# A change to a kernel

A Trainium2 kernel in Tile. Each change is traced through the code before it is run; then its result is given, and at the end why.

## The inputs

From the reference program:

~~~python
D_MODEL = 1024
BATCH = 1
SEQ = 1024
DEPTH = 1
PLE_DIM = 256
NORM_EPS = 1e-6
S5_WIDTH = 512
S5_GROUP = 16
S5_GROUPS = S5_WIDTH // S5_GROUP
S5_STATE = 64
S5_DT_MIN = 1e-3
S5_DT_MAX = 1e-1
LRU_WIDTH = 1280
LRU_HEADS = 10
LRU_HEAD_DIM = LRU_WIDTH // LRU_HEADS
LRU_C = 8.0
CONV_WIDTH = 4
IN_SPLITS = (
    S5_WIDTH,
    2 * S5_WIDTH,
    2 * S5_WIDTH + LRU_WIDTH,
    2 * S5_WIDTH + 2 * LRU_WIDTH,
    2 * S5_WIDTH + 2 * LRU_WIDTH + D_MODEL,
)
IN_COLS = 2 * S5_WIDTH + 2 * LRU_WIDTH + 2 * D_MODEL
kernel_name = 'hybrid_s5_rglru_gated_parallel'
~~~

The reference program's inputs, by name, type and shape:

~~~text
x: float32 [1, 1024, 1024]
p: float32 [1, 1, 1024, 256]
g_pre: float32 [1, 1024]
w_in: float32 [1, 1024, 5632]
s5_a_re: float32 [1, 32, 64]
s5_a_im: float32 [1, 32, 64]
s5_log_dt: float32 [1, 32]
s5_b_re: float32 [1, 32, 64, 16]
s5_b_im: float32 [1, 32, 64, 16]
s5_c_re: float32 [1, 32, 16, 64]
s5_c_im: float32 [1, 32, 16, 64]
s5_d: float32 [1, 512]
w_glu: float32 [1, 512, 1024]
w_bs: float32 [1, 512, 1024]
conv_w: float32 [1, 4, 1280]
conv_b: float32 [1, 1280]
lru_w_a: float32 [1, 10, 128, 128]
lru_b_a: float32 [1, 1280]
lru_w_x: float32 [1, 10, 128, 128]
lru_b_x: float32 [1, 1280]
lru_lambda: float32 [1, 1280]
w_bl: float32 [1, 1280, 1024]
w_out: float32 [1, 1024, 1024]
g_post: float32 [1, 1024]
w_ple: float32 [1, 256, 1024]
w_ple_gate: float32 [1, 1024, 1024]
~~~

## The kernel

This version passes the check below. Parts that the changes do not touch are left out, as marked.

~~~python
import math
from contextlib import ExitStack
import concourse.bass as bass
import concourse.tile as tile
from concourse import mybir
from concourse._compat import with_exitstack
from concourse.masks import make_identity
F32 = mybir.dt.float32
F32R = mybir.dt.float32r
I32 = mybir.dt.int32
AF = mybir.ActivationFunctionType
ALU = mybir.AluOpType
PSUM = bass.MemoryType.PSUM
DRAM = bass.MemoryType.DRAM
P = 128
NT = 1024
HT = 512
ND = 8
NS = 4
NL = 10
EPS = 1e-6
MAGIC = 12582912.0
LOG2E = 1.4426950408889634
LN2_HI = 0.693359375
LN2_LO = -2.12194440e-4
TWO_PI = (6.28125, 0.0019340515136718750, 1.2552365660667419e-06, -4.6957524e-10)
# ... lines 27 to 33 stand in the diff
        first = len(blocks)
        blocks.extend(names)
        return (first, len(names))
    def cut(c):
        for o in range(0, c[1], 4):
            quads.append(("plain", c, o, min(4, c[1] - o)))
    def col(name, m, ks):
        return [(name, k, m) for k in ks]
# ... lines 42 to 66 stand in the diff
                pairs("w_glu", [(4 + j, j) for j in js], NS)
        if d == 0:
            for ks in (range(0, 4), range(4, 8), range(8, 10)):
                plain(col("w_bl", 0, ks) + col("w_bl", 1, ks))
        elif d > 1:
            for ks in (range(0, 8), range(8, 10)):
                plain(col("w_bl", d, ks))
    for d in range(0, ND, 4):
        pairs("w_bs", [(d, d + 1), (d + 2, d + 3)], NS)
    def outs(m, ks):
        cut(chunk(col("w_out", m, ks) + col("w_out", m + 2, ks)))
# ... lines 78 to 80 left out
    for m in range(0, ND, 2):
        c0, c1 = (chunk(col("w_out", m + i, range(ND))) for i in range(2))
        quads.extend((part, c0, c1, 4) for part in ("O2", "S3", "S1", "O4" if m else "S4"))
    for m, ks in ((1, hi), (5, hi), (4, hi)):
        outs(m, ks)
    cs = [chunk(col("w_ple_gate", m, range(ND))) for m in range(ND)]
    for h in range(2):
        if not h:
            for ks in (lo, hi):
                cut(chunk(col("w_ple_gate", 0, ks) + col("w_ple_gate", 1, ks)))
        for c in cs[0 if h else 2:]:
# ... lines 92 to 98 stand in the diff
    def __init__(self, ctx, tc, src):
        self.nc = tc.nc
        self.src = src
        self.rawp = ctx.enter_context(tc.tile_pool(name="wraw", bufs=self.RAW))
        self.tmp = ctx.enter_context(tc.tile_pool(name="wtmp", bufs=1))
        self.ring = ctx.enter_context(tc.tile_pool(name="wring", bufs=self.RING))
        self.raws = {}
        self.live = [[], []]
        self.loads = 0
        self.fetched = 0
        self.ready = []
        self.done = []
# ... lines 111 to 113 left out
    def load(self, c):
        if c[1] == 2:
            t = self.tmp.tile([P, 2 * P], F32, tag="rawg", name=f"wraw{self.loads}")
        else:
            t = self.rawp.tile([P, 8 * P], F32, tag="raw", name=f"wraw{self.loads}")
        self.loads += 1
        self.nc.sync.dma_start(t[:, :c[1] * P], self.src[:, c[0] * P:(c[0] + c[1]) * P])
        return t
    def fetch(self, upto):
        while self.fetched <= min(upto, len(QUADS) - 1):
            q = QUADS[self.fetched]
            need = 2 if q[0] in FIRST else 1 if q[0] == "plain" and q[2] == 0 else 0
            small = need == 1 and q[1][1] == 2
# ... lines 127 to 139 stand in the diff
        while len(self.ready) <= min(upto, len(QUADS) - 1):
            i = len(self.ready)
            self.fetch(i)
            q = QUADS[i]
            s = self.sums
            if q[0] == "O2" and len(self.done) < i:
                return
            def add(name, a, b, op, into=None):
                if into is None:
                    s[name] = self.tmp.tile([P, HT], F32, tag=name, name=f"w{name}_{i}")
                else:
                    s[name] = s[into]
# ... lines 152 to 161 stand in the diff
                add("S1", "A21", "A22", ALU.add)
                add("S2", "S1", "A11", ALU.subtract)
            if q[0] in ("S4", "O4"):
                add("S4", "A12", "S2", ALU.subtract, "S2")
            if q[0] == "S3":
                add("S3", "A11", "A21", ALU.subtract, "A21")
            self.ready.append((s[q[0].replace("O", "S")], 4))
    def make(self, upto):
        nc = self.nc
        while len(self.done) <= min(upto, len(QUADS) - 1):
            i = len(self.done)
            self.sum(i)
            src, n = self.ready[i]
# ... lines 175 to 177 left out
            nc.scalar.activation(hi, src, AF.Copy)
            self.owed.append((i, lo, src, hi))
            self.done.append(t)
    def lows(self, upto):
        while self.owed and self.owed[0][0] <= upto:
            _, lo, src, hi = self.owed.pop(0)
            self.nc.vector.tensor_tensor(lo, src, hi.bitcast(F32), ALU.subtract)
    def next(self):
        self.make(self.pos)
        self.lows(self.pos)
        t = self.done[self.pos]
        n = QUADS[self.pos][3]
        self.pos += 1
        return [(t[:, 0, b, :], t[:, 1, b, :]) for b in range(n)]
    def ahead(self, held=1):
        n = self.pos + self.RING - 1 - held
        self.make(n)
        self.lows(n - 1)
        self.fetch(n + 8)
        self.sum(n + 2)
@with_exitstack
def tile_hybrid_trunk(
    ctx: ExitStack,
    tc: tile.TileContext,
    x: bass.AP,
    p: bass.AP,
    w: bass.AP,
    cpar: bass.AP,
    spar: bass.AP,
    out: bass.AP,
):
    nc = tc.nc
# ... lines 210 to 217 stand in the diff
    def page(i, name, dt=F32R):
        return page_pool[i].tile([P, 2 * NT], dt, tag=f"pg{i}", name=name)
    ple_d = dram.tile([ND, P, NT], F32, name="ple_d")
    sgl_d = dram.tile([ND, P, NT], F32, name="sgl_d")
# ... lines 222 to 228 stand in the diff
        t = const.tile(shape, dt, name=name)
        if value is not None:
            V.memset(t, value)
        return t
    ones = cst([P, P], "ones", 1.0)
    ident = cst([P, P], "ident")
    make_identity(nc, ident)
    halfpi = cst([P, 1], "halfpi", math.pi / 2)
    cp_t = cst([P, sum(n for _, n in CPAR)], "cp_t")
    sp8 = cst([P, NL], "sp8")
    nsp8 = cst([P, NL], "nsp8")
# ... lines 240 to 244 left out
    gpre, gpost, conv_w, conv_b, b_a, b_x = (
        cp[n] for n in ("g_pre", "g_post", "conv_w", "conv_b", "b_a", "b_x"))
    HALF = [slice(0, HT), slice(HT, NT)]
    def split(hi, lo, src, eng=None):
        S.activation(hi, src, AF.Copy)
        (eng or V).tensor_tensor(lo, src, hi.bitcast(F32), ALU.subtract)
    def three(ps, wb, xb, start, stop, more=False):
        (wh, wl), (xh, xl) = wb, xb
        T.matmul(ps, wh, xh, start=start, stop=False, skip_group_check=more)
        T.matmul(ps, wh, xl, start=False, stop=False, skip_group_check=more)
# ... lines 255 to 260 stand in the diff
            if next(g, bg) is bg:
                bg.remove(g)
    def drain():
        while bg:
            tick()
    def plain(nk, rhs, name, halves=(0, 1), wblocks=None):
        ps = {h: bank(f"ps_{name}_{h}") for h in halves}
        k = 0
        while k < nk:
            if wblocks is None:
                W.ahead()
            for wb in (wblocks or W.next()):
                for h in halves:
                    three(ps[h], wb, rhs(k, h), k == 0, k == nk - 1)
                k += 1
# ... lines 276 to 283 stand in the diff
                wb += W.next()
            n = len(wb) // 2
            for k in range(k0, k0 + n):
                pre(k)
                if k % 2 == 0:
                    W.ahead(2)
                for t in range(2):
                    for h in range(2):
# ... lines 292 to 298 stand in the diff
            q = W.next()
            for i in rng:
                for k in range(kh):
                    three(banks[i], q[i * kh + k], ops[op](k), start and k == 0, k == kh - 1, not start)
            tick()
        def banks(n):
# ... lines 305 to 312 stand in the diff
        ys = banks("Y")
        run("T2", ys, True)
        for i in rng:
            V.tensor_tensor(u2[i], u2[i], ys[i], ALU.add)
        post()
        run("B21", xs, False)
        for i in rng:
# ... lines 320 to 327 stand in the diff
            for i in rng:
                V.tensor_tensor(c22[i], c22[i] if n else u2[i], bs[i], ALU.add)
                if n:
                    done(i, "22", c22[i])
            post()
        for n, (_, bs, which, op) in enumerate(mid):
            run(op, bs, False)
            for i in rng:
                c = dest(i, which)
                c = u2[i] if n and c is None else c
                V.tensor_tensor(c, u2[i], bs[i], ALU.add)
                done(i, which, c)
            post()
    def build_ops(q, ops, lo_eng):
        q11, q12, q21, q22 = q
        split(*ops["B11"], q11, lo_eng())
        split(*ops["B22"], q22, lo_eng())
        yield
        V.tensor_tensor(q11, q12, q11, ALU.subtract)
        V.tensor_tensor(q12, q22, q12, ALU.subtract)
        V.tensor_tensor(q22, q22, q11, ALU.subtract)
        split(*ops["T2"], q22, lo_eng())
        yield
        split(*ops["B21"], q21, lo_eng())
        V.tensor_tensor(q21, q21, q22, ALU.subtract)
        split(*ops["T3"], q12, lo_eng())
        yield
        split(*ops["T1"], q11, lo_eng())
        split(*ops["T4"], q21, lo_eng())
        yield
    def tok_rstd(v, ssq, n, name, res, diag):
        nch = n // P
        ps = px.tile([P, HT], F32, tag="px", name=f"pst_{name}")
# ... lines 361 to 365 left out
        V.tensor_scalar(var, ps[:, :nch], 1.0 / (ND * P), EPS, ALU.mult, ALU.add)
        S.activation(sd, var, AF.Sqrt)
# ... lines 368 to 373 left out
        for h in range(n // HT):
            pb = px.tile([P, HT], F32, tag="px", name=f"psb_{name}_{h}")
# ... lines 376 to 382 left out
            res.append(pb)
        yield
    def pexp(take, src, n):
        x0, kf, q, e, m1 = (take(n) for _ in range(5))
# ... lines 387 to 391 left out
        V.tensor_scalar(kf, kf, MAGIC, None, ALU.subtract)
# ... lines 393 to 407 left out
        V.tensor_scalar(q, sc, 0.5, None, ALU.subtract)
# ... lines 409 to 415 left out
    def weave(*gens):
        gens = list(gens)
        while gens:
            for g in list(gens):
                if next(g, weave) is weave:
                    gens.remove(g)
            yield
# ... lines 423 to 430 stand in the diff
    prob = pctx.enter_context(tc.tile_pool(name="prob", bufs=1))
    pro = pctx.enter_context(tc.tile_pool(name="pro", bufs=1))
    x_half = [pool.tile([P, 4, NT], F32, name=f"xt{i}") for i, pool in enumerate((pro, prob))]
    def xt(k, s=slice(0, NT)):
        return x_half[k // 4][:, k % 4, s]
    def two_rows(i, name, dt=F32):
        return page(i, name, dt).rearrange("p (k n) -> p k n", k=2)
    sdp = two_rows(9, "sdp")
    ssq = sdp[:, 0]
    pf, p_hi, p_lo = two_rows(12, "pf"), two_rows(3, "p_hi", F32R), two_rows(6, "p_lo", F32R)
    sqs = [two_rows(i, f"sqs{i}") for i in (0, 1)]
    ple_sb = [two_rows(i, f"ple_sb{i}") for i in (4, 5, 13, 2)]
    scratch = page(8, "scratch", F32)
    NPAR = sum(n for _, n in SPAR)
    NPT = NPAR - 2048
    pt = scratch[:, :NPT]
    braw = page(7, "braw", F32)
    ET = mybir.EngineType
    ctx.enter_context(tc.manual_schedule(engines={ET.PE, ET.DVE, ET.Activation, ET.Pool}))
# ... lines 450 to 461 left out
    def load_x(ks):
        for k in ks:
            nc.sync.dma_start(xt(k), x[k * P:(k + 1) * P, :])
    W.fetch(0)
    for k in range(2):
        for h in range(2):
            nc.sync.dma_start(pf[:, k, HALF[h]], p[k * P:(k + 1) * P, HALF[h]])
    nc.sync.dma_start(cp_t, cpar)
    nc.sync.dma_start(pt, spar[:, :NPT])
    W.fetch(1)
    load_x(range(0, 3))
    W.fetch(2)
# ... lines 474 to 489 left out
    def s5_params():
# ... lines 491 to 503 left out
        ex1, _ = yield from pexp(take, ex_in, 58)
# ... lines 505 to 547 left out
        kq, sn, cs, cosm = (take(160) for _ in range(4))
# ... lines 549 to 553 left out
        S.activation(sn, ph, AF.Sin, scale=0.5)
        S.activation(cs, ph, AF.Sin, scale=-0.5, bias=halfpi)
# ... lines 556 to 598 left out
        def wide(t, sign):
            if sign:
                s_ = take(32)
                G.tensor_tensor(s_, t, sgn.to_broadcast([P, 32]), ALU.mult)
                t = s_
            return t.unsqueeze(2).to_broadcast([P, 32, 16])
        b1, b2, bt = (g32(braw[:, 512 * j:512 * j + 512]) for j in range(3))
        yield
        zrb, zis = wide(zr, False), wide(zi, True)
        G.tensor_tensor(bb_1, b1, zrb, ALU.mult)
        G.tensor_tensor(bt, b2, zis, ALU.mult)
        G.tensor_tensor(bb_1, bb_1, bt, ALU.subtract)
        yield
        zib, zrs = wide(zi, False), wide(zr, True)
# ... lines 613 to 617 left out
    def prep_steps(n):
        for _ in range(n):
            next(prep, None)
    def prep_exp(n):
        for _ in range(n):
            if not seen:
                seen.extend(["exp"] * (next(prep) == "exp"))
    def prep_until(mark):
        while next(prep, mark) != mark:
            pass
    prep_exp(24)
    def square(k):
        sq = sqs[k % 2][:, k // 2 % 2] if k else ssq
        if k == 1:
            G.tensor_tensor(sq, xt(k), xt(k), ALU.mult)
        else:
            S.activation(sq, xt(k), AF.Square)
        if k:
            for h in range(2) if k == ND - 1 else (slice(None),):
                s = HALF[h] if k == ND - 1 else h
                V.tensor_tensor(ssq[:, s], ssq[:, s], sq[:, s], ALU.add)
                if k < 7:
                    prep_exp(3)
    rb = []
    stats = tok_rstd(pro.tile([P, 4 * ND], F32, name="rs_pre"), ssq, NT, "pre", rb, sdp[:, 1])
    squares = {0: (0,), 1: (1, 2), 2: (3,), 3: (4, 5), 4: (6, 7)}
    for m in range(ND):
        if m % 2 == 0:
            wb = W.next()
# ... lines 647 to 661 stand in the diff
        if m == 3:
            W.fetch(11)
    for _ in stats:
        pass
    hq = {n: [quarter(page(i0 + j, f"h{n}{j}")) for j in range(2)]
          for n, i0 in (("B11", 0), ("B21", 4), ("B12", 10), ("B22", 12))}
    def hplain(k, h):
        hi, lo = hq[f"B{1 + k // 4}{1 + h}"]
        return hi[:, k % 4, :], lo[:, k % 4, :]
    def h_hi(k):
        for h in range(2):
            xs = xt(k, HALF[h])
            V.scalar_tensor_tensor(xs, xs, gpre[:, k:k + 1], rb[h], ALU.mult, ALU.mult)
            S.activation(hplain(k, h)[0], xs, AF.Copy)
    def h_build(k):
        if k == 0:
            h_hi(0)
        elif 0 < k < ND - 1:
            h_hi(k + 1)
        for h in range(2):
            hi, lo = hplain(k, h)
            (G if k in ((4, 7), (0, 2, 3, 4))[h] else V).tensor_tensor(lo, xt(k, HALF[h]), hi.bitcast(F32), ALU.subtract)
        if k <= 0:
            h_hi(k + 1)
        if k == ND - 1:
            prep_until("den")
    def u_out(m, ps, tile):
        for h in range(2):
            up = tile(h).rearrange("p (j k) -> p j k", j=8)
            S.activation(up.rearrange("p j k -> p k j"), ps[h].rearrange("p (k j) -> p k j", j=8), AF.Copy)
# ... lines 692 to 734 stand in the diff
    cc = wk.tile([P, 2, 512], F32, tag="cc", name="cc")
    nc.sync.dma_start(cc, spar[:, NPT + 1024:].rearrange("p (r n) -> p r n", r=2))
    c_1, c_2 = (g32(cc[:, i]) for i in range(2))
    cosv = cosp[:, 32:].rearrange("p (m i) -> p m i", m=8)
    sinv = sinp[:, 32:].rearrange("p (m i) -> p m i", m=8)
    s5 = {}
    def s5_table(hb):
        i0 = 2 * hb
        tt = wk.tile([P, 2, 2, P], F32, tag="tt", name=f"tt{hb}", bufs=2)
        s5["tt", hb] = tt
        sb = wk.tile([P, 2, 2, 64], F32, tag="sb", name=f"sb{hb}")
        V.memset(tt[:, 0, :, 0:1], 1.0)
        V.memset(tt[:, 1, :, 0:1], 0.0)
        for m in range(7):
            n = 1 << m
            er = cosv[:, m + 1, i0:i0 + 2].unsqueeze(1).unsqueeze(3).to_broadcast([P, 2, 2, n])
            ei = sinv[:, m + 1, i0:i0 + 2].unsqueeze(1).unsqueeze(3).to_broadcast([P, 2, 2, n])
            src = tt[:, :, :, 0:n]
            dst = tt[:, :, :, n:2 * n]
            V.tensor_tensor(dst, src, er, ALU.mult)
            V.tensor_tensor(sb[:, :, :, :n], src, ei, ALU.mult)
            V.tensor_tensor(dst[:, 0], dst[:, 0], sb[:, 1, :, :n], ALU.subtract)
            V.tensor_tensor(dst[:, 1], dst[:, 1], sb[:, 0, :, :n], ALU.add)
# ... lines 758 to 761 left out
    def s5_out_weights(hb):
        if hb == 0:
            G.tensor_tensor(cc[:, 0], cc[:, 0], sgn.to_broadcast([P, 512]), ALU.mult)
        ca = wk.tile([P, 4, 9, 16], F32, tag="ca", name=f"ca{hb}", bufs=2)
# ... lines 766 to 771 left out
        G.tensor_tensor(ca, ca, t9, ALU.subtract)
    def s5_main(hb, table, before):
        b, i0, g0 = hb // 2, 2 * hb, 4 * (hb % 2)
        ta = wk.tile([P, 2, 2, P], F32, tag="ta", name=f"ta{hb}")
# ... lines 776 to 796 left out
        ps = px.tile([P, HT], F32, tag="px", name=f"pwin{hb}")
# ... lines 798 to 803 left out
        ps = px.tile([P, HT], F32, tag="px", name=f"pkt{hb}")
# ... lines 805 to 812 left out
        pin = px.tile([P, 2, 2, P], F32, tag="px", name=f"pin{hb}")
# ... lines 814 to 818 left out
        for g2 in range(2):
            for r in range(2):
                S.activation(pq[64 * g2:64 * g2 + 64, r], pin[64 * r:64 * r + 64, :, g2, :], AF.Copy)
# ... lines 822 to 824 left out
        V.tensor_tensor(ta, pq, cosb, ALU.mult)
        V.tensor_tensor(tb, pq, sinb, ALU.mult)
        V.tensor_tensor(q[:, 0], ta[:, 0], tb[:, 1], ALU.add)
        V.tensor_tensor(q[:, 1], ta[:, 1], tb[:, 0], ALU.subtract)
# ... lines 829 to 834 left out
        next(table, None)
        e = P - 1
        V.tensor_tensor(ta, q, cosb, ALU.mult)
# ... lines 838 to 840 left out
        for g2 in range(2):
            s = slice(64 * g2, 64 * g2 + 64)
            V.tensor_tensor(q[:64, :, g2, 1:], ta[s, 0, :, :e], tb[s, 1, :, :e], ALU.subtract)
            V.tensor_tensor(q[64:, :, g2, 1:], ta[s, 1, :, :e], tb[s, 0, :, :e], ALU.add)
        next(table, None)
        yield
        def finish():
            for _ in table:
                pass
            ysb = wk.tile([P, 4, P], F32, tag="ysb", name=f"ysb{hb}")
            ps = px.tile([P, HT], F32, tag="px", name=f"py{hb}")
# ... lines 852 to 856 left out
            S.activation(ysb.rearrange("p g k -> p (g k)"), ps, AF.Gelu_apprx_tanh)
            nc.sync.dma_start(y_d[b][:, :, g0:g0 + 4].rearrange("j c g k -> (j c) g k"), ysb)
        return finish
    def s5_all():
        yield from s5_table(0)
        s5_out_weights(0)
        before = lambda: None
        for hb in range(8):
# ... lines 865 to 968 stand in the diff
        return t, {n: (lambda k, v=v: (v[:, 0, k, :], v[:, 1, k, :])) for n, v in t.items()}
    gops = {}
    gel = []
    def gel_load():
        for i in range(2):
            gel.append(page(i, f"gel{i}", F32).rearrange("p (k j c) -> p k j c", k=2, j=8))
# ... lines 975 to 1026 stand in the diff
              for a in range(4)]
        yield from build_ops(
            gq, {n: [v[:, s].rearrange("p k (c j) -> p k c j", j=8) for s in range(2)] for n, v in gt.items()},
            iter((G, G, V, V, G, V, V)).__next__)
    def ylr(k, h):
        return yl[k][:, 0, HALF[h]], yl[k][:, 1, HALF[h]]
    def bl(ds):
        gs = {}
        for d in ds:
            for h in range(2):
                gs[d, h] = h2.tile([P, HT], F32, tag=f"g{d % 2}{h}", name=f"blg{d}{h}")
                nc.sync.dma_start(gs[d, h], sgl_d[d][:, HALF[h]])
        ps = two(NL, ylr, "bl") if len(ds) > 1 else [plain(NL, ylr, f"bl{ds[0]}")]
        for t, d in enumerate(ds):
            for h in range(2):
                V.tensor_tensor(gs[d, h], gs[d, h], ps[t][h], ALU.mult)
                nc.sync.dma_start(ms_d[d][:, HALF[h]], gs[d, h])
    bg.append(gel_build())
    bl((0, 1))
    bl((2,))
    drain()
    ysf = [page(i, f"ysf{i}", F32).rearrange("p (k n) -> p k n", k=2) for i in range(2)]
    for js, kk in (((0, 2), 0), ((1, 3), 1)):
        for i in range(2):
            nc.sync.dma_start(ysf[i][:, kk, :], sil_d[js[i]])
    et = quarter(page(11, "et", F32))
    ec = [h2.tile([P, HT], F32, tag=f"g0{i}", name=f"ec{i}") for i in range(2)]
    def glu(kk):
        def dest(i, which):
            return {"12": None, "22": ec[i], "21": et[:, 2 + i, :]}[which]
        def done(i, which, v):
            y = ysf[i][:, kk, HALF[int(which[1]) - 1]]
            if which[0] == "1":
                t = et[:, 2 + i, :]
                S.activation(t, v, AF.Sigmoid)
                V.tensor_tensor(y, y, t, ALU.mult)
            if which == "21":
                V.tensor_tensor(y, y, v, ALU.mult)
            elif which == "12":
                V.tensor_tensor(y, y, ec[i], ALU.mult)
        strassen(gops, 2, 2, [et[:, i, :] for i in range(2)], f"E{kk}", dest, done)
    glu(0)
    glu(1)
# ... lines 1070 to 1077 stand in the diff
    bg.append(ys_build())
    for d in range(3, ND):
        bl((d,))
    drain()
    mpg = ((7, 8, 12, 13), (14, 15, 16, 17))
    def quads8(idx, name):
        t = [[quarter(page(idx[2 * s + q], f"{name}{s}{q}")) for q in range(2)] for s in range(2)]
        return lambda s, k: t[s][k // 4][:, k % 4, :]
    mg = {q: quarter(page(i, f"mg{q}", F32)) for q, i in ((11, 3), (21, 4), (12, 5), (22, 6))}
    mop = {}
    def op(name, i):
        mop[name] = [quarter(page(i + s, f"m{name}{s}")) for s in range(2)]
    def lagged(lo, src, hi, eng=None, copy=False):
        if copy:
            V.tensor_copy(hi, src)
        else:
            S.activation(hi, src, AF.Copy)
        late.append((eng or V, lo, src, hi))
        flush(1)
    def flush(n=0):
        while len(late) > n:
            eng, lo, src, hi = late.pop(0)
            eng.tensor_tensor(lo, src, hi.bitcast(F32), ALU.subtract)
    def op_split(name, k, src, copy=False):
        lagged(mop[name][1][:, k, :], src, mop[name][0][:, k, :], V, copy)
    op("B11", 7)
    op("B21", 9)
    gsp = [quarter(page(i, f"gsp{i}", F32)) for i in (0, 11)]
    mlp = quarter(page(1, "mlp", F32))
    ftp = quarter(page(2, "ftp", F32))
    slot = [0, 0]
    todo, late, mls = [], [], []
    def prefetch():
        while len(mls) < min(len(todo), 3):
            _, _, row, h = todo[len(mls)]
            slot[1] += 1
            ml = mlp[:, slot[1] % 4, :]
            nc.sync.dma_start(ml, ms_d[row][:, HALF[h]])
            mls.append(ml)
    def merge(n):
        for _ in range(min(n, len(todo))):
            g, v, row, h = todo.pop(0)
            ml = mls.pop(0)
# ... lines 1121 to 1128 left out
    for d in range(0, ND, 4):
        def dest(i, which, d=d):
            return None if which == "12" else ftp[:, 2 * int(which[1]) - 2 + i, :]
        def done(i, which, v, d=d):
            row, h = d + 2 * i + int(which[0]) - 1, int(which[1]) - 1
            n = slot[0] = slot[0] + 1
            g = gsp[n // 4 % 2][:, n % 4, :]
            nc.sync.dma_start(g, sgs_d[row][:, HALF[h]])
            if which == "11":
                V.tensor_tensor(g, g, v, ALU.mult)
                v = None
            todo.append((g, v, row, h))
            prefetch()
        u2 = [h2.tile([P, HT], F32, tag=f"g{d // 4}{i}", name=f"Fu{i}{d}") for i in range(2)]
# ... lines 1143 to 1146 left out
    def out_ops():
        merge(len(todo))
        yield
        tmp = quarter(page(1, "mtmp", F32))
        op("T2", 12)
        op("T3", 14)
        for k in range(4):
            q11, q12, q22 = (mg[q][:, k, :] for q in (11, 12, 22))
# ... lines 1155 to 1185 left out
    sq = [h2.tile([P, HT], F32, tag=f"g{i}0", name=f"sq{i}") for i in range(2)]
# ... lines 1187 to 1208 left out
        for k, wb in enumerate(W.next()):
            three(ps, wb, (hi[:, k, :], lo[:, k, :]), start and k == 0, k == 3, not start)
        tick()
    xs = [bank(f"oX{p}") for p in range(4)]
# ... lines 1213 to 1224 left out
        ps = bank(f"oY{p_}")
# ... lines 1226 to 1229 left out
        ps = bank(f"oZ{p_}")
        product(ps, "T3", True)
        V.tensor_tensor(c21, u, ps, ALU.add)
        ps = bank(f"oW{p_}")
# ... lines 1234 to 1237 left out
        ps = bank(f"oV{p_}")
# ... lines 1239 to 1241 left out
    drain()
# ... lines 1243 to 1256 left out
        for _ in st:
# ... lines 1258 to 1268 left out
    def gate_half(h, hl):
        def rhs(k, _):
            return hl(0, k), hl(1, k)
# ... lines 1272 to 1281 left out
        for m in range(ND):
            pl = plp[:, m % 4, :]
            nc.sync.dma_start(pl, ple_d[m][:, HALF[h]])
            sb = sbp[:, m % 4, :]
# ... lines 1286 to 1295 left out
            for c in range(2):
                cs = slice(c * HT // 2, (c + 1) * HT // 2)
# ... lines 1298 to 1303 left out
    for name, row in (("T4", 1), ("T4", 3), ("T4", 5), ("T4", 7), ("B21", 4), ("B21", 6)):
        c, ps = mixt(row, 0), bank(f"oV{row}")
# ... lines 1306 to 1309 left out
    drain()
    bg.append(post_half(0))
    gate_half(1, x1hl[1])
    drain()
    gate_half(0, x1hl[0])
def kernel(**inputs):
# ... lines 1316 to 1329 left out
    def stacked(re, im):
        def rows(t):
            return t.transpose(1, 0, 2).reshape(64, 512)
# ... lines 1333 to 1358 left out
    aps = [
        nc.dram_tensor(n, t.shape, mybir.dt.from_np(t.dtype), kind="ExternalInput").ap()
        for n, t in arrays.items()
    ]
    aps.append(nc.dram_tensor("out_t", (NT, NT), F32, kind="ExternalOutput").ap())
# ... lines 1364 to 1367 left out
~~~

## The check

Each version is built for the chip and then run in the instruction-level simulator with its race detector on. The run must end, and the outputs must be finite and agree with the reference within bounds. A version can fail by a data race, a semaphore race, a deadlock, NaN or inf, wrong values, a read of memory that it has not written, or a refusal by the build. The simulator fills memory that was never written with NaN and refuses most reads of bytes that still belong to an earlier tile. Tile gives a tile its slot at its first write; tiles of one tag take their slots in the order in which the code first writes them, while other ready work may be reordered; a deadlock over slots is found when the kernel is built.

## Change 1, to the kernel above

~~~diff
--- before.py
+++ after.py
@@ -27,7 +27,6 @@
 CPAR = (("g_pre", 8), ("g_post", 8), ("lam", 10), ("b_a", 10), ("b_x", 10), ("conv_b", 10), ("conv_w", 40))
 SPAR = (("a_re", 48), ("a_im", 48), ("log_dt", 48), ("d_skip", 32), ("b", 1024), ("c", 1024))
 PARTS = ("A11", "S2", "A12", "S3", "S1", "A22", "S4")
-PARTS_EARLY_12 = ("A11", "S2", "A12", "S1", "S3", "S4", "A22")
 def weight_plan():
     blocks, quads = [], []
     def chunk(names):
@@ -42,25 +41,31 @@
     def plain(names):
         for o in range(0, len(names), 8):
             cut(chunk(names[o:o + 8]))
-    def pairs(name, rows, nk, gates=None, parts=PARTS):
+    def pairs(name, rows, nk, parts=PARTS):
         h = nk // 2
         lo, hi = range(h), range(h, nk)
         c0 = chunk([b for ks in (lo, hi) for r in rows for b in col(name, r[0], ks)])
         c1 = chunk([b for ks in (lo, hi) for r in rows for b in col(name, r[1], ks)])
-        for n, part in enumerate(parts):
+        for part in parts:
             quads.append((part, c0, c1, 4))
-            if n == 0 and gates is not None:
-                plain([("w_a", gates, 0), ("w_x", gates, 0)])
     for m in range(0, ND, 2):
         plain(col("w_ple", m, range(2)) + col("w_ple", m + 1, range(2)))
     for m in range(0, NS, 2):
         for ks in (range(4), range(4, ND)):
             plain(col("w_in", m, ks) + col("w_in", m + 1, ks))
-    for m in (36, 38, 40, 42, 28, 30, 32, 34, 4):
-        pairs("w_in", [(m, m + 1)], ND)
+    for m in (*range(36, 44), *range(28, 36), 4, 5):
+        plain(col("w_in", m, range(ND)))
+    def gated(m, head):
+        c = chunk(col("w_in", m, range(ND)))
+        quads.append(("plain", c, 0, 4))
+        if head >= 0:
+            plain([("w_a", head, 0), ("w_x", head, 0)])
+        quads.append(("plain", c, 4, 4))
     for m in range(NL):
-        pairs("w_in", [(8 + m, 18 + m)], ND, m - 1 if m else None, PARTS_EARLY_12)
-    pairs("w_in", [(6, 7)], ND, NL - 1)
+        gated(8 + m, m - 1)
+        plain(col("w_in", 18 + m, range(ND)))
+    gated(6, NL - 1)
+    plain(col("w_in", 7, range(ND)))
     for d in range(ND):
         if d == 3:
             for js in ((0, 2), (1, 3)):
@@ -92,7 +97,16 @@
             cut(c)
     return blocks, quads
 BLOCKS, QUADS = weight_plan()
-FIRST = {"A11": 6, "O2": 3}
+FIRST = ("A11", "O2")
+def chunk_users():
+    last, begun = {}, {}
+    for i, q in enumerate(QUADS):
+        for c in q[1:2] if q[0] == "plain" else q[1:3]:
+            if q[0] in FIRST or q[0] == "plain" and q[2] == 0:
+                begun[c] = i
+            last[begun[c], c] = i
+    return last
+LAST = chunk_users()
 class Weights:
     RING = 6
     RAW = 4
@@ -127,13 +141,9 @@
             live = self.live[small] = [i for i in self.live[small] if i >= len(self.done) - len(self.owed)]
             if need + len(live) > (1 if small else self.RAW):
                 return
-            if need:
-                last = self.fetched + (FIRST[q[0]] if need == 2 else 1 if q[1][1] > 4 else 0)
-                last += q[0] == "A11" and self.fetched + 1 < len(QUADS) and QUADS[self.fetched + 1][0] == "plain"
-                live += [last] * need
-                self.raws[self.fetched] = [self.load(c) for c in q[1:1 + need]]
-            elif q[0] == "plain":
-                self.raws[self.fetched] = self.raws[self.fetched - 1]
+            for c in q[1:1 + need]:
+                live.append(LAST[self.fetched, c])
+                self.raws[c] = self.load(c)
             self.fetched += 1
     def sum(self, upto):
         G = self.nc.gpsimd
@@ -152,10 +162,10 @@
                 G.tensor_tensor(s[name], s[a], s[b], op)
             if q[0] == "plain":
                 _, c, o, n = q
-                self.ready.append((self.raws[i][0][:, o * P:(o + n) * P], n))
+                self.ready.append((self.raws[c][:, o * P:(o + n) * P], n))
                 continue
             if q[0] in FIRST:
-                r0, r1 = self.raws[i]
+                r0, r1 = (self.raws[c] for c in q[1:3])
                 s.update(A11=r0[:, :HT], A12=r0[:, HT:], A21=r1[:, :HT], A22=r1[:, HT:])
             if q[0] in ("S2", "O2"):
                 self.lows(i)
@@ -210,8 +220,9 @@
     V, S, G, T = nc.vector, nc.scalar, nc.gpsimd, nc.tensor
     const = ctx.enter_context(tc.tile_pool(name="const", bufs=1))
     dram = ctx.enter_context(tc.tile_pool(name="dram", bufs=1, space=DRAM))
-    pp = ctx.enter_context(tc.tile_pool(name="pp", bufs=6, space=PSUM))
     px = ctx.enter_context(tc.tile_pool(name="px", bufs=2, space=PSUM))
+    wide_ctx = ExitStack()
+    pw2 = wide_ctx.enter_context(tc.tile_pool(name="pw2", bufs=3, space=PSUM))
     W = Weights(ctx, tc, w)
     pages = ctx.enter_context(tc.tile_pool(name="pages", bufs=1))
     page_pool = {i: pages for i in range(14)}
@@ -222,7 +233,7 @@
     sgs_d = dram.tile([ND, P, NT], F32, name="sgs_d")
     sil_d = dram.tile([NS, P, NT], F32, name="sil_d")
     ms_d = dram.tile([ND, P, NT], F32, name="ms_d")
-    yl_d = dram.tile([NL, P, NT], F32, name="yl_d")
+    yl_d = dram.tile([P, NT], F32, name="yl_d")
     u_d = dram.tile([NS, 8, 16, 8, P], F32, name="u_d")
     y_d = dram.tile([NS, 8, 16, 8, P], F32, name="y_d")
     def cst(shape, name, value=None, dt=F32):
@@ -255,6 +266,8 @@
         T.matmul(ps, wl, xh, start=False, stop=stop, skip_group_check=more)
     def bank(name):
         return pp.tile([P, HT], F32, tag="pp", name=name)
+    def wide(name):
+        return pw2.tile([P, NT], F32, tag="pw2", name=name)
     bg = []
     def tick():
         for g in list(bg):
@@ -276,8 +289,9 @@
             if wblocks is None:
                 tick()
         return ps
-    def two(nk, rhs, name, pre=lambda k: None):
-        ps = [[bank(f"ps_{name}{t}_{h}") for h in range(2)] for t in range(2)]
+    def two(nk, rhs, name, pre=lambda k: None, ps=None):
+        if ps is None:
+            ps = [[bank(f"ps_{name}{t}_{h}") for h in range(2)] for t in range(2)]
         for k0 in range(0, nk, 4):
             wb = W.next()
             if k0 + 4 <= nk:
@@ -292,7 +306,19 @@
                         three(ps[t][h], wb[t * n + k - k0], rhs(k, h), k == 0, k == nk - 1)
                 tick()
         return ps
-    def strassen(ops, kh, npr, pool, name, dest, done, early_12=False, post=lambda: None):
+    def rows(rhs, name, between=lambda: None):
+        ps = wide(f"ps_{name}")
+        for q in range(2):
+            W.ahead()
+            for b, wb in enumerate(W.next()):
+                for h in range(2):
+                    three(ps[:, HALF[h]], wb, rhs(4 * q + b, h), q + b == 0, q * b == 3)
+                if b % 2:
+                    tick()
+            if q == 0:
+                between()
+        return ps
+    def strassen(ops, kh, npr, u2, name, dest, done, post=lambda: None):
         rng = range(npr)
         def run(op, banks, start):
             W.ahead()
@@ -305,8 +331,6 @@
             return [bank(f"{name}{n}{i}") for i in rng]
         xs = banks("X")
         run("B11", xs, True)
-        u2 = pool if isinstance(pool, list) else [
-            pool.tile([P, HT], F32, tag=f"u2{i}", name=f"{name}u2{i}", bufs=1) for i in rng]
         for i in rng:
             S.activation(u2[i], xs[i], AF.Copy)
         post()
@@ -320,8 +344,6 @@
             done(i, "11", xs[i])
         post()
         mid = [("T3", banks("Z"), "21", "T4"), ("T1", banks("W"), "12", "B22")]
-        if early_12:
-            mid.reverse()
         c22 = [dest(i, "22") for i in rng]
         for n, (op, bs, _, _) in enumerate(mid):
             run(op, bs, True)
@@ -423,8 +445,6 @@
     def quarter(t):
         return t.rearrange("p (k n) -> p k n", n=HT)
     tc.swap_default_side()
-    u2x = ExitStack()
-    u2p = u2x.enter_context(tc.tile_pool(name="u2p", bufs=1))
     s5x = ExitStack()
     sk = s5x.enter_context(tc.tile_pool(name="sk", bufs=1))
     pctx = ExitStack()
@@ -647,15 +667,16 @@
         if m == 7:
             prep_exp(100)
             next(stats)
-        ps = plain(2, lambda k, h: (p_hi[:, k, HALF[h]], p_lo[:, k, HALF[h]]), f"ple{m}",
-                   wblocks=wb[2 * (m % 2):2 * (m % 2) + 2])
+        ps = wide(f"ps_ple{m}")
+        for k in range(2):
+            for h in range(2):
+                three(ps[:, HALF[h]], wb[2 * (m % 2) + k], (p_hi[:, k, HALF[h]], p_lo[:, k, HALF[h]]), k == 0, k == 1)
         for k in squares.get(m, ()):
             square(k)
         if m == 7:
             next(stats)
         sb = ple_sb[m // 2][:, m % 2]
-        for h in range(2):
-            S.activation(sb[:, HALF[h]], ps[h], AF.Copy)
+        S.activation(sb, ps, AF.Copy)
         nc.sync.dma_start(ple_d[m], sb)
         if m in (2, 3, 5, 6):
             W.make({2: 2, 3: 3, 5: 5, 6: 7}[m])
@@ -692,43 +713,21 @@
             nc.sync.dma_start(
                 u_d[m].rearrange("g c j k -> (g c) j k")[:, :, 64 * h:64 * h + 64], up)
     ups = quarter(page(9, "ups", F32))
-    for t, ps in enumerate(two(ND, hplain, "u0", h_build)):
+    def pair_of(name):
+        return [[t[:, HALF[h]] for h in range(2)] for t in (wide(f"ps_{name}{i}") for i in range(2))]
+    for t, ps in enumerate(two(ND, hplain, "u0", h_build, pair_of("u0"))):
         u_out(t, ps, lambda h: ups[:, 2 * t + h, :])
-    def t_sum(k):
-        q11, q12, q21, q22 = (xt(4 * (a // 2) + k, HALF[a % 2]) for a in range(4))
-        V.tensor_tensor(q11, q12, q11, ALU.subtract)
-        V.tensor_tensor(q12, q22, q12, ALU.subtract)
-        V.tensor_tensor(q22, q22, q11, ALU.subtract)
-        V.tensor_tensor(q21, q21, q22, ALU.subtract)
-    def t_split(n, i0, a):
-        hops[n] = [quarter(page(i0 + j, f"h{n}{j}")) for j in range(2)]
-        for k in range(4):
-            split(hops[n][0][:, k, :], hops[n][1][:, k, :], xt(4 * (a // 2) + k, HALF[a % 2]))
-    def t_build():
-        t_sum(0)
-        t_sum(1)
-        yield
-        prep_steps(2)
-        t_sum(2)
-        t_sum(3)
-        yield
-        prep_steps(2)
-        t_split("T2", 2, 3)
+    def prep_rest():
+        for _ in range(2):
+            yield
+            prep_steps(2)
         yield
         for _ in prep:
             pass
-        yield
-        t_split("T4", 10, 2)
-        yield
-        t_split("T3", 6, 1)
-        yield
-        t_split("T1", 8, 0)
-    hops = {n: hq[n] for n in ("B11", "B21", "B22")}
-    bg.append(t_build())
-    u2, u3 = two(ND, hplain, "u2")
+    bg.append(prep_rest())
+    u2, u3 = two(ND, hplain, "u2", ps=pair_of("u2"))
     u_out(2, u2, lambda h: pro.tile([P, HT], F32, tag=f"up{h}", name=f"up{h}"))
     drain()
-    hop = {n: (lambda k, t=t: (t[0][:, k, :], t[1][:, k, :])) for n, t in hops.items()}
     pctx.close()
     ev = s5x.enter_context(tc.tile_pool(name="ev", bufs=2))
     wk = s5x.enter_context(tc.tile_pool(name="wk", bufs=1))
@@ -865,104 +864,93 @@
             before = yield from s5_main(hb, s5_table(hb + 1) if hb < 7 else iter(()), before)
         yield
         before()
+    def light(wm, dst, silu, tile, between=lambda: None):
+        ps = rows(hplain, f"L{wm}", between)
+        t = tile(f"sg_{wm}")
+        S.activation(t, ps, AF.Sigmoid)
+        if silu:
+            V.tensor_tensor(t, t, ps, ALU.mult)
+        nc.sync.dma_start(dst, t)
     def ev_tile(name):
-        return ev.tile([P, HT], F32, tag="c", name=name, bufs=4)
-    def light(wm, m, dst, silu, pool, tmp):
-        def dest(i, which):
-            return tmp(f"c{which}_{wm}")
-        def done(i, which, c):
-            row, h = m + int(which[0]) - 1, int(which[1]) - 1
-            t = c
-            if which == "11" or silu:
-                t = tmp(f"sg{which}_{wm}")
-            S.activation(t, c, AF.Sigmoid)
-            if silu:
-                V.tensor_tensor(t, t, c, ALU.mult)
-            nc.sync.dma_start(dst[row][:, HALF[h]], t)
-        strassen(hop, 4, 1, u2p, f"L{wm}", dest, done)
+        return ev.tile([P, NT], F32, tag="c", name=name)
     def u_last():
-        u_out(3, u3, lambda h: ev_tile(f"up3{h}"))
+        up = ev_tile("up3")
+        u_out(3, u3, lambda h: up[:, HALF[h]])
         yield
     bg.append(u_last())
     bg.append(s5_all())
-    for m in range(0, ND, 2):
-        light(36 + m, m, sgl_d, False, ev, ev_tile)
-    for m in range(0, ND, 2):
-        light(28 + m, m, sgs_d, False, ev, ev_tile)
-    light(4, 0, sil_d, True, ev, ev_tile)
+    for m in range(ND):
+        light(36 + m, sgl_d[m], False, ev_tile)
+    for m in range(ND):
+        light(28 + m, sgs_d[m], False, ev_tile)
+    for m in range(2):
+        light(4 + m, sil_d[m], True, ev_tile)
     drain()
     s5x.close()
     lctx = ExitStack()
     l1 = lctx.enter_context(tc.tile_pool(name="l1", bufs=1))
-    def lru_pair(m):
-        xp = l1.tile([P, NT + 3], F32, tag="xp", name=f"xp{m}")
+    yl_home = {m: i for m, i in enumerate((2, 3, 6, 7, 8, 9, 4, 5, 10, 11))}
+    yl, yl_raw = {}, {}
+    def yl_page(m):
+        t = page(yl_home[m], f"yl{m}", F32).rearrange("p (s n) -> p s n", s=2)
+        yl[m] = t.bitcast(F32R)
+        return t
+    def lru_head(m):
+        w_ = [conv_w[:, 4 * m + j:4 * m + j + 1] for j in range(4)]
         c = l1.tile([P, NT], F32, tag="c", name=f"c{m}", bufs=2)
         g = l1.tile([P, NT], F32, tag="g", name=f"g{m}", bufs=2)
-        w_ = [conv_w[:, 4 * m + j:4 * m + j + 1] for j in range(4)]
-        def taps(h, js):
-            cs = c[:, HALF[h]]
-            for j in js:
-                xs = xp[:, h * HT + j:h * HT + j + HT]
-                if j == 3:
-                    V.tensor_scalar(cs, xs, w_[3], conv_b[:, m:m + 1], ALU.mult, ALU.add)
-                else:
-                    V.scalar_tensor_tensor(cs, xs, w_[j], cs, ALU.mult, ALU.add)
-        def dest(i, which):
-            if which == "12":
-                return xp[:, 3 + HT:]
-            return g[:, HALF[int(which[1]) - 1]]
-        def done(i, which, v):
-            if which == "11":
-                V.memset(xp[:, 0:3], 0.0)
-                S.activation(xp[:, 3:3 + HT], v, AF.Copy)
-                bg.append(lru_rest(m, taps, c, g))
-            elif which == "12":
-                taps(1, (3, 0, 1, 2))
-        strassen(hop, 4, 1, u2p, f"R{m}", dest, done, True)
-    def lru_rest(m, taps, c, g):
-        taps(0, (3, 0))
-        yield
-        taps(0, (1, 2))
-        yield
-        chl = [l1.tile([P, 2, HT], F32R, tag=f"chl{h}", name=f"chl{m}{h}") for h in range(2)]
-        split(chl[0][:, 0], chl[0][:, 1], c[:, HALF[0]])
-        yield
-        yield
-        r = l1.tile([P, NT], F32, tag="r", name=f"r{m}")
-        i = l1.tile([P, NT], F32, tag="i", name=f"i{m}")
-        wb = W.next()
-        def gates(h):
-            for t, b, bias in ((r, wb[0], b_a), (i, wb[1], b_x)):
-                ps = px.tile([P, HT], F32, tag="px", name=f"pg{m}{h}")
-                three(ps, b, (chl[h][:, 0], chl[h][:, 1]), True, True)
-                S.activation(t[:, HALF[h]], ps, AF.Sigmoid, bias=bias[:, m:m + 1])
-        gates(0)
-        V.tensor_copy(chl[1][:, 0], c[:, HALF[1]])
-        V.tensor_tensor(chl[1][:, 1], c[:, HALF[1]], chl[1][:, 0], ALU.subtract)
-        yield
-        ta = l1.tile([P, NT], F32, tag="ta", name=f"lta{m}")
-        sq = l1.tile([P, NT], F32, tag="sq", name=f"sq{m}")
-        gates(1)
-        S.activation(sq, g, AF.Sigmoid)
-        yield
-        S.activation(ta, r, AF.Tanh, scale=sp8[:, m:m + 1])
-        V.tensor_tensor(i, i, c, ALU.mult)
-        V.tensor_tensor(g, g, sq, ALU.mult)
-        yield
-        S.activation(r, r, AF.Exp, scale=nsp8[:, m:m + 1])
-        yield
-        S.activation(sq, r, AF.Square)
-        yield
-        V.scalar_tensor_tensor(ta, sq, 1.0, ta, ALU.add, ALU.mult)
-        S.activation(ta, ta, AF.Sqrt)
-        V.tensor_tensor(i, i, ta, ALU.mult)
-        V.tensor_tensor_scan(sq, r, i, 0.0, ALU.mult, ALU.add)
-        for _ in range(3 if m < NL - 1 else 1):
-            yield
-        V.tensor_tensor(g, sq, g, ALU.mult)
-        nc.sync.dma_start(yl_d[m], g)
+        r, i, ta, sq = (l1.tile([P, NT], F32, tag=n, name=f"{n}{m}") for n in ("r", "i", "ta", "sq"))
+        chl = l1.tile([P, 2, NT], F32R, tag="chl", name=f"chl{m}")
+        def conv(ps):
+            S.activation(c, ps, AF.Identity, scale=w_[3], bias=conv_b[:, m:m + 1])
+            for d in (1, 2, 3):
+                V.scalar_tensor_tensor(c[:, d:], ps[:, :NT - d], w_[3 - d], c[:, d:], ALU.mult, ALU.add)
+        def early():
+            yield
+            for h in range(2):
+                split(chl[:, 0, HALF[h]], chl[:, 1, HALF[h]], c[:, HALF[h]])
+        def gate(ps):
+            S.activation(sq, ps, AF.Sigmoid)
+            V.tensor_tensor(g, sq, ps, ALU.mult)
+        def gates():
+            wb = W.next()
+            for h in range(2):
+                for t, b, bias in ((r, wb[0], b_a), (i, wb[1], b_x)):
+                    ps = px.tile([P, HT], F32, tag="px", name=f"pg{m}{h}")
+                    three(ps, b, (chl[:, 0, HALF[h]], chl[:, 1, HALF[h]]), True, True)
+                    S.activation(t[:, HALF[h]], ps, AF.Sigmoid, bias=bias[:, m:m + 1])
+            bg.append(late())
+        def late():
+            S.activation(ta, r, AF.Tanh, scale=sp8[:, m:m + 1])
+            V.tensor_tensor(i, i, c, ALU.mult)
+            yield
+            S.activation(r, r, AF.Exp, scale=nsp8[:, m:m + 1])
+            S.activation(sq, r, AF.Square)
+            yield
+            V.scalar_tensor_tensor(ta, sq, 1.0, ta, ALU.add, ALU.mult)
+            S.activation(ta, ta, AF.Sqrt)
+            yield
+            V.tensor_tensor(i, i, ta, ALU.mult)
+            V.tensor_tensor_scan(sq, r, i, 0.0, ALU.mult, ALU.add)
+            yield
+            t = l1.tile([P, NT], F32, tag=f"yr{m}", name=f"yr{m}") if m in (6, 7) else g
+            V.tensor_tensor(t, sq, g, ALU.mult)
+            yl_raw[m] = t
+            if m == NL - 1:
+                nc.sync.dma_start(yl_d, t)
+            if m < 6:
+                yl_page(m)
+                S.activation(yl[m][:, 0], t, AF.Copy)
+                yield
+                V.tensor_tensor(yl[m][:, 1], t, yl[m][:, 0].bitcast(F32), ALU.subtract)
+        return conv, early, gate, gates
+    between = lambda: None
     for m in range(NL):
-        lru_pair(m)
+        conv, early, gate, gates = lru_head(m)
+        conv(rows(hplain, f"rx{m}", between))
+        bg.append(early())
+        gate(rows(hplain, f"rg{m}"))
+        between = gates
     def op_pages(names, idx):
         t = {n: page(i, f"{names}{n}").rearrange("p (s k n) -> p s k n", s=2, k=2)
              for n, i in zip(("B11", "T2", "B21", "T3", "T1", "T4", "B22"), idx)}
@@ -975,52 +963,24 @@
         for b in range(NS):
             for g in range(8):
                 nc.sync.dma_start(gel[b // 2][16 * g:16 * g + 16, b % 2], y_d[b][:, :, g].rearrange("j c k -> c j k"))
-    yl = [None] * NL
-    def yl_page(m):
-        t = page(2 + m, f"yl{m}", F32).rearrange("p (s n) -> p s n", s=2)
-        nc.sync.dma_start(t[:, 1], yl_d[m])
-        yl[m] = t.bitcast(F32R)
-        return t
-    def yl_split(m, t):
-        if m in (2, 3, 6, 8):
-            S.activation(yl[m][:, 0], t[:, 1], AF.Copy)
+    light(6, sil_d[2], True, lambda name: l1.tile([P, NT], F32, tag="c", name=name, bufs=2), between)
+    light(7, sil_d[3], True, lambda name: l1.tile([P, 2, NT], F32R, tag="chl", name=name).bitcast(F32)[:, 0])
+    drain()
+    gel_load()
+    for m in range(6, NL):
+        t = yl_page(m)
+        if m % 2:
+            V.tensor_copy(yl[m][:, 0], yl_raw[m])
         else:
-            V.tensor_copy(yl[m][:, 0], t[:, 1])
-        (G if m in (2, 3, 6, 9) else V).tensor_tensor(yl[m][:, 1], t[:, 1], t[:, 0], ALU.subtract)
-    def yl_make():
-        ts = []
-        for pages_, splits in ((0, 0), (2, 0), (4, 0), (6, 0), (8, 2), (9, 3), (10, 4), (10, 7), (10, 8), (10, 10)):
-            while len(ts) < pages_:
-                ts.append(yl_page(len(ts)))
-            if splits == 4:
-                gel_load()
-            while yl_done[0] < splits:
-                yl_split(yl_done[0], ts[yl_done[0]])
-                yl_done[0] += 1
-            yield
-    yl_done = [0]
-    ylg = yl_make()
-    bg.append(ylg)
-    spare = []
-    for tag, nb in (("xp", 1), ("c", 2)):
-        t = l1.tile([P, NT + 3 if tag == "xp" else NT], F32, tag=tag, name=f"spare_{tag}", bufs=nb)
-        spare += [t[:, HALF[0]], t[:, HALF[1]]]
-    def spare_tile(name):
-        spare.append(spare.pop(0))
-        return spare[-1]
-    light(6, 2, sil_d, True, l1, spare_tile)
-    for gen in [g for g in bg if g is not ylg]:
-        for _ in gen:
-            pass
-        bg.remove(gen)
+            S.activation(yl[m][:, 0], yl_raw[m], AF.Copy)
+        V.tensor_tensor(yl[m][:, 1], yl_raw[m], t[:, 0], ALU.subtract)
     lctx.close()
-    u2x.close()
+    wide_ctx.close()
+    pp = ctx.enter_context(tc.tile_pool(name="pp", bufs=6, space=PSUM))
     rp = ctx.enter_context(tc.tile_pool(name="rp", bufs=1))
     page_pool.update({i: rp for i in (14, 15, 16, 17, 18)})
     h2 = ctx.enter_context(tc.tile_pool(name="h2", bufs=1))
     def gel_build():
-        while ylg in bg:
-            yield
         gt, gop = op_pages("ge", range(12, 19))
         gops.update(gop)
         gq = [gel[a // 2][:, :, :, 64 * (a % 2):64 * (a % 2) + 64].rearrange("p k j c -> p k c j")
@@ -1070,8 +1030,10 @@
     yt, yop = op_pages("ys", range(12, 19))
     def ys_build():
         t = yl_page(NL - 1)
-        yield
-        yl_split(NL - 1, t)
+        nc.sync.dma_start(t[:, 1], yl_d)
+        yield
+        V.tensor_copy(yl[NL - 1][:, 0], t[:, 1])
+        V.tensor_tensor(yl[NL - 1][:, 1], t[:, 1], t[:, 0], ALU.subtract)
         for kk in range(2):
             yield from build_ops([ysf[a // 2][:, kk, HALF[a % 2]] for a in range(4)],
                                  {n: [v[:, s, kk, :] for s in range(2)] for n, v in yt.items()}, lambda: V)
~~~

### Trace

**Step 1. Hunks in order.**
- Plan: `PARTS_EARLY_12` goes. `w_in` blocks outside the prologue become plain 8-block chunks, and `gated` puts a 2-block gate quad between a chunk's halves.
- `chunk_users`/`LAST` replace the `FIRST` offsets. `fetch` and `sum` key `raws` by chunk, not by quad index.
- PSUM: `pp` (6 banks) moves late. `pw2` (3 tiles of 4 KiB) opens beside `px`.
- `yl_d` becomes `[P, NT]`. `wide`, `two(..., ps=)` and `rows` are new; `strassen` loses its pool and `early_12`.
- `u2p` goes. The ple products use `wide` tiles.
- u phase: `pair_of`, and `prep_rest` in place of `t_build`; `hops`/`hop` go.
- `light` is rewritten; `ev` tag `c` is `[P, NT]` with 2 buffers.
- `lru_head` replaces `lru_pair`/`lru_rest`. `yl_home` remaps the yl pages.
- Tail: `light(6)`, `light(7)`, drain, `gel_load`, four yl pages, closes, `pp`. `ys_build` reloads head 9.

**Step 2. Does weight order match consumption?** `light(36..43)`, `light(28..35)` and `light(4), light(5)` each call `W.next()` twice, and the plan gives two quads each. Head 0: `gated(8, -1)` gives two quads, as `between` is empty; `plain` on 18 gives two. Head 5: quad, gates of head 4, quad, then two for 23. `rows` calls `between()` only `if q == 0`, exactly where `gated` inserts them. End: `gated(6, NL - 1)` meets `light(6, ..., between)` with `between` being head 9's gates, then 7. Column 8+m feeds `conv` and 18+m feeds `gate`. The orders agree.

**Step 3. Can `raws[c]` be missing or stale?** `need` is 2 at A11/O2 and 1 at a plain quad with offset 0. `begun` is set on the same conditions, so `LAST[self.fetched, c]` exists. A11 ends at i+6 and O2 at i+3, as the old offsets had it. The `w_ple_gate` chunks of `cs[2:]` load twice: chunk 2 comes first among twelve quads of `cs[2:]`, then again after four more quads. Fetch leads by about eight and `sum` by two behind that, so the first load is already in `ready` when the key is overwritten.

**Step 4. Can fetch stall on a raw that `sum` needs?** In `ahead`, after `make(n)` and `lows(n-1)`, one low is owed, so chunks with last >= n are live. Quad n+2 may need a load while chunks covering n and n+1 live: two or fewer, plus one is 3 <= 4; before an A11 pair it is 2+2 = 4. Gate chunks come 5 quads apart: the previous one, at n-3, is below n, so the single `rawg` is free. `live` holds.

**Step 5. Ring.** `rows` calls `ahead()` at pos p, making through p+4, whose slot belonged to p-2; that quad's matmuls are already emitted. After the gates at p+1, pos p+2 makes p+6 over quad p, also emitted. Six slots suffice.

**Step 6. PSUM.** 2 + 3*2 = 8 banks. Each matmul writes `ps[:, HALF[h]]`, one 2 KiB bank. `start` is true at `q + b == 0` for both halves, `stop` at q=1, b=3. The Trainium skill's advanced-details page permits one instruction to read several banks. In `conv` the first DVE read follows ACT's write of `c`, in `gate` ACT's write of `sq`; so the two engines do not overlap on a bank. u3 stays unread into the first `light`: its slot is wanted by a later row's tile, while `u_last` runs on the first tick of L36. `wide_ctx.close()` precedes `pp`, and nothing calls `bank` before that: both early `two` calls pass `ps`, and no `plain` or `strassen` call comes earlier. The `wide` inside `s5_params` shadows only locally.

**Step 7. Are the h operands still intact?** `hplain` reads pages 0, 1, 4, 5, 10, 11, 12, 13 through `light(7)`. During the heads, `yl_home` writes only 2, 3, 6, 7, 8, 9. Page 8 (scratch) and 7 (braw) belong to `prep`, exhausted by `prep_rest` on its fourth tick; `two` gives eight, and `drain()` follows. Page 9 is `ups`, stored early. Pages 4, 5, 10, 11 and gel's 0, 1 are written after `light(7)`.

**Step 8. Head timing with single buffers.** Each `rows` ticks 4 times. Head m: rx m, conv, `early` queued; in rg m tick 1 yields and tick 2 splits `chl`; then `gate`. rx m+1: two ticks, `gates(m)`, `late(m)` queued, two ticks (Tanh and i*c; Exp and Square), conv m+1, then in rg m+1 four ticks: sqrt; scan; product and yl hi; yl lo. Only then does `gate(m+1)` write `sq`.
- `sq`: last read of head m is the product on tick 3 of rg m+1, before `gate(m+1)`.
- `r`, `i`, `ta`: last read by tick 2 of rg m+1; `gates(m+1)` comes in rx m+2.
- `chl`: head m's is read by `gates(m)`; head m+1 splits later.
- `c`, two buffers: read in late's first step, before conv m+1.

For these tags every reader is emitted before the next tile of its tag is first written, which also removes a slot cycle.

**Step 9. Raw results.** Heads 0..5 finish in `late`. Heads 6, 7 go to `yr6`, `yr7`. Heads 8, 9 stay in the two `g` slots, and no later `g` exists. Head 9: gates inside `light(6)`, two steps there, three in `light(7)`. `sg_6` takes tag `c`, in head 8's slot; `sg_7` takes `chl` after `gates(9)`. `drain()` precedes the `yl_raw` reads, and `lctx.close()` follows them.

**Step 10. Conv values.** The old tap was w[j]*x[t+j-3]; the new one is `c[:, d:] += ps[:, :NT - d]*w_[3 - d]`, that is w[3-d]*x[t-d], the same sum. Columns 0..2 keep only the valid taps, so no pad is needed. One PSUM tensor input, legal on VectorE.

**Step 11. Space.** `l1`: c 8192, g 8192, r/i/ta/sq 16384, chl 8192, yr 8192 = 49152 bytes. The later phase, which already fitted, holds `rp` 5*8192 = 40960 plus the four h2 tags g00..g11 of 2048 = 49152 over the same base. `l1` therefore fits. `ev` `c` is 8192 bytes before and after.

**Step 12. Head 9's reload.** `et` takes page 11 after `bl((2,))` has read yl[9]. `ys_build` loads `yl_d`, written whole in `late(9)`, on tick one and splits on tick two; `bl((3,))` needs k=9 only in its third quad. Closed by `nc.sync.dma_start(yl_d, t)`.

**Step 13. Weighing.** No fault was found. The riskiest new access is the late `yl_raw[8]`/`yl_raw[9]` read from rotating `g`, closed by `bufs=2` and no further `g` tile; next is the `l1` space, closed by equality with `rp` plus `h2`. Left-out lines hold pool details and the host packing of `BLOCKS`. The forecast is a pass.

Verdict before the run: it passes the check (chance of passing: 87 in 100).

### Result

The version passed the check. It also gave the right result on a Trainium2 chip.

## Why change 1 passed

A near version deadlocked:

~~~text
DeadlockException: Deadlock detected!
Tile wraw68_4987 (needed by I-4988, InstDMACopy from kernel.py::134) is waiting for a slot of tag 'rawg' of pool 'wtmp' (bufs=1); all of that tag's slots are held by wraw62_4462.
Tile wraw63_4636 (needed by I-4637, InstDMACopy from kernel.py::134) is waiting for a slot of tag 'raw' of pool 'wraw' (bufs=4); all of that tag's slots are held by wraw58_4213, wraw59_4304, wraw60_4377, wraw61_4460.
Tile sg_6_4492 (needed by I-4493, InstActivation from kernel.py::870) is waiting for a slot of tag 'r' of pool 'l1' (bufs=1); all of that tag's slots are held by r9_4245.
[cut]
~~~

From that version to this one:

~~~diff
--- before.py
+++ after.py
@@ -934,16 +934,14 @@
             V.tensor_tensor_scan(sq, r, i, 0.0, ALU.mult, ALU.add)
             yield
+            t = l1.tile([P, NT], F32, tag=f"yr{m}", name=f"yr{m}") if m in (6, 7) else g
+            V.tensor_tensor(t, sq, g, ALU.mult)
+            yl_raw[m] = t
+            if m == NL - 1:
+                nc.sync.dma_start(yl_d, t)
             if m < 6:
-                t = yl_page(m)
-                V.tensor_tensor(t[:, 1], sq, g, ALU.mult)
-                S.activation(yl[m][:, 0], t[:, 1], AF.Copy)
+                yl_page(m)
+                S.activation(yl[m][:, 0], t, AF.Copy)
                 yield
-                V.tensor_tensor(yl[m][:, 1], t[:, 1], t[:, 0], ALU.subtract)
-            else:
-                t = g if m > 7 else l1.tile([P, NT], F32, tag=f"yr{m}", name=f"yr{m}")
-                V.tensor_tensor(t, sq, g, ALU.mult)
-                yl_raw[m] = t
-                if m == NL - 1:
-                    nc.sync.dma_start(yl_d, t)
+                V.tensor_tensor(yl[m][:, 1], t, yl[m][:, 0].bitcast(F32), ALU.subtract)
         return conv, early, gate, gates
     between = lambda: None
@@ -966,8 +964,6 @@
             for g in range(8):
                 nc.sync.dma_start(gel[b // 2][16 * g:16 * g + 16, b % 2], y_d[b][:, :, g].rearrange("j c k -> c j k"))
-    def l1_tile(tag):
-        return lambda name: l1.tile([P, NT], F32, tag=tag, name=name)
-    light(6, sil_d[2], True, l1_tile("r"), between)
-    light(7, sil_d[3], True, l1_tile("i"))
+    light(6, sil_d[2], True, lambda name: l1.tile([P, NT], F32, tag="c", name=name, bufs=2), between)
+    light(7, sil_d[3], True, lambda name: l1.tile([P, 2, NT], F32R, tag="chl", name=name).bitcast(F32)[:, 0])
     drain()
     gel_load()
~~~

The tightest place is the hand-over from head 9 to `light(6, ...)`. `between()` runs `gates` for head 9 after the first quad of L6, so `late` for head 9 gets only two ticks before `sg_6` is written. By then `Tanh`/`i*c` and `Exp`/`Square` are issued. The scan `V.tensor_tensor_scan(sq, r, i, 0.0, ...)` is two steps further on, in L7.

The near version put `sg_6` in tag `r` (one slot). Its message names `sg_6_4492` waiting for a slot held by `r9_4245`. `r9` is freed only after that scan, which the code issues on VectorE behind `V.tensor_tensor(t, t, ps, ALU.mult)`, and that needs `sg_6`: a cycle. The `raw` and `rawg` waits are likely followers, since the weights stop being consumed.

Here `sg_6` uses tag `c` with `bufs=2`. It takes head 8's slot, whose last read, `V.tensor_tensor(i, i, c, ALU.mult)`, was issued in the previous head's span. `sg_7` takes `chl`, last read by the gate matmuls of head 9, issued earlier. The deciding rule is the check's slot rule together with in-order issue; the message confirms it.

The trace in hindsight. Steps 8 and 9 decided it: the tick count per head, then "`sg_6` takes tag `c`, in head 8's slot" and "`sg_7` takes `chl` after `gates(9)`". The recounts agree: 2 + 3 steps for head 9, 49152 bytes on both sides, 8 banks, five quads per head.

Step 3 has one false number: "sum by two behind that". `self.fetch(n + 8)` and `self.sum(n + 2)` put `sum` six quads behind `fetch`. The conclusion stands, since chunk 2 of `w_ple_gate` is reloaded 16 quads after its first load.

The last step ranked the `g` slots as riskiest; the near run shows that the tag of `sg_6` was the sharper point. The pass settles the doubts on space and on the left-out host packing.

To carry over. When a tile borrows another tile's single-slot tag in software-pipelined code, count the generator steps issued before its first write. On engines whose order `tc.manual_schedule` fixes, a reader of the old tile issued later, behind work that needs the new tile, is a deadlock at build.
